# A change to a kernel

A Trainium2 kernel in raw Bass. Each change is traced through the code before it is run; then its result is given, and at the end why.

## The inputs

From the reference program:

~~~python
D_MODEL = 1024
BATCH = 1
SEQ = 512
DEPTH = 1
N_MEM = 256
GDN_HEADS = 8
GDN_DK = 128
GDN_DV = 128
GDN_KW = GDN_HEADS * GDN_DK
GDN_VW = GDN_HEADS * GDN_DV
SHORT_CONV = 4
CHUNK = 64
CONV_CH = D_MODEL
CONV_WIDTH = 31
XATTN_HEADS = 4
XATTN_HD = D_MODEL // XATTN_HEADS
D_FF = 2816
QKV_W = 2 * GDN_KW + GDN_VW
IN_SIZES = (QKV_W, GDN_VW, GDN_HEADS, GDN_HEADS, 2 * CONV_CH, 2 * D_MODEL)
IN_WIDTH = QKV_W + GDN_VW + 2 * GDN_HEADS + 2 * CONV_CH + 2 * D_MODEL
DN_ALPHA = (2 * DEPTH) ** 0.25
DN_BETA = (8 * DEPTH) ** -0.25
LN_EPS = 1e-5
RMS_EPS = 1e-6
_first_inputs = first_inputs
_narrow_inputs = first_inputs
D_MIX = 2 * D_MODEL
SSD_WIDTH = D_MIX // 2
SSD_HEAD_DIM = 64
SSD_HEADS = SSD_WIDTH // SSD_HEAD_DIM
SSD_GROUPS = 2
SSD_HPG = SSD_HEADS // SSD_GROUPS
SSD_STATE = 128
SSD_CONV = 5
SSD_CHUNK = 64
XBC_WIDTH = SSD_WIDTH + 2 * SSD_GROUPS * SSD_STATE
HG_WIDTH = D_MIX - SSD_WIDTH
HG_EXPAND = 128
HG_HEADS = HG_WIDTH // HG_EXPAND
HG_DK = HG_EXPAND
def setup_inputs(seed=0):
    out = dict(first_inputs(seed))
    for name, value in second_inputs(seed + 1).items():
        if name != "x":
            out[name + "_2"] = value
    for name, value in third_inputs(seed + 2).items():
        if name != "x":
            out[name + "_3"] = value
    return out
def setup_inputs(seed=0):
    import zlib
    import numpy as np
    out = dict(_drawn_inputs(seed))
    spreads = {}
    factors = {'d_skip_2': 62.518, 'e_sgu_ln_b_3': 2.696}
    for name, (base, spread) in spreads.items():
        noise = np.random.default_rng([zlib.crc32(name.encode()), seed]).standard_normal(out[name].shape)
        drawn = base * np.exp(spread * noise) if base else spread * noise
        out[name] = __import__('jax').numpy.asarray(drawn.astype(out[name].dtype))
    for name, factor in factors.items():
        out[name] = (out[name] * factor).astype(out[name].dtype)
    return out
~~~

## The kernel

This version passes the check below. Parts that the changes do not touch are left out, as marked.

~~~python
import math
from contextlib import ExitStack
from itertools import zip_longest
import concourse.bass as bass
from concourse import mybir
F32 = mybir.dt.float32
U32 = mybir.dt.uint32
ALU = mybir.AluOpType
ACT = mybir.ActivationFunctionType
AX = mybir.AxisListType.X
MUL, ADD, SUB, MAX, MIN = ALU.mult, ALU.add, ALU.subtract, ALU.max, ALU.min
TOK = 512
NT = 4
D = 1024
# ... lines 15 to 20 stand in the diff
          ("b_conv_out", 8), ("ln2_g", 8), ("ln2_b", 8), ("ln3_g", 8), ("ln3_b", 8),
          ("ln4_g", 8), ("ln4_b", 8), ("ada_b_2", 48), ("norm_mix_w_2", 8), ("norm_mlp_w_2", 8),
          ("conv_w_2", 60), ("conv_b_2", 12), ("ssd_norm_w_2", 8), ("hg_lower_bounds_2", 16),
          ("hg_norm_w_2", 1), ("final_norm_w_2", 8), ("e_norm_g_3", 8), ("e_conv_w_3", 24),
          ("e_sgu_ln_g_3", 8), ("e_sgu_ln_b_3", 8), ("o_norm_g_3", 8), ("o_mu_3", 50),
# ... lines 26 to 37 left out
        self.dry, self.at, self.count = True, {}, {}
# ... lines 39 to 44 left out
        self.at[step] = (sem, self.count[sem.name])
        return sem
class Counting:
    def op(self, *args, **kwargs):
# ... lines 49 to 62 stand in the diff
        if name == "dve":
            self.pick, self.recip, self.scan = eng.copy_predicated, eng.reciprocal, eng.tensor_tensor_scan
            self.reduce = eng.tensor_reduce
    def wait_ge(self, sem, value):
        if sem is not None and self.seen.get(sem.name, 0) < value:
            self.seen[sem.name] = value
            self.e.wait_ge(sem, value)
    def inc(self, sem, *step):
        self.at.add(sem, 1, step)
        self.latest = self.at.at[step]
        return sem
    def also(self, *step):
        self.at.at[step] = self.latest
# ... lines 76 to 90 left out
        before = self.user.get(k)
# ... lines 92 to 100 left out
    def __init__(self, name, W, c0, nf, nk, X, ready, tok=False):
        self.name, self.W, self.c0, self.nf, self.nk, self.X, self.ready = name, W, c0, nf, nk, X, ready
# ... lines 103 to 112 left out
def staggered(gens, between=iter(()), n=0):
    active = []
    gens = list(gens)
    while gens or active:
        if gens:
            active.append(gens.pop(0))
        active = [g for g in active if next(g, True) is None]
        for _ in range(n):
            next(between, None)
def c3(a):
    return a.rearrange("p (c b) -> p c b", b=128)
def assemble(nc, ctx, io, out):
    at = Marks()
    def sb(name, shape):
        return ctx.enter_context(nc.sbuf_tensor(name, shape, F32))
    sem = {}
# ... lines 129 to 139 left out
    T = [sb(f"tmp{i}", [128, 516])[:, :] for i in range(8)]
    t512 = [t[:, 0:TOK] for t in T]
# ... lines 142 to 150 left out
    def const(name):
        i = CONSTS.index(name)
# ... lines 153 to 155 left out
    def prow(name):
        o = 0
        for n, k in ROWS:
            if n == name:
# ... lines 160 to 165 stand in the diff
        for q in ENGINES:
            if ("fence", q, *step) in at.at:
                e.wait_ge(*at("fence", q, *step))
# ... lines 169 to 173 left out
    def pe_pair(pe, g, j):
        s, m, n = sem["pe", "dense"], min(2, g.nf - j), g.X.ap.shape[2]
        into = [banks.take(g.name, j + f) for f in range(m)]
        for kg in range(0, g.nk, 8):
            kk = min(8, g.nk - kg)
# ... lines 179 to 181 left out
            for f in range(m):
# ... lines 183 to 185 left out
                for k in range(kk):
                    pe.wait_ge(*at(*g.ready, kg + k))
# ... lines 188 to 213 left out
    def pe_tok(pe, g, ncols):
        s = sem["pe", "dense"]
        for j in range(0, ncols, 256):
# ... lines 217 to 220 left out
            for t in range(g.X.ap.shape[2] // 128):
# ... lines 222 to 224 left out
                for k in range(g.nk):
                    pe.wait_ge(*at(*g.ready, k))
# ... lines 227 to 230 left out
    def sp_weights(sp):
        for (g, j, kg), slot, before in weights.order:
# ... lines 233 to 235 left out
            if before:
                sp.wait_ge(*at("w used", before[0].name, *before[1:]))
# ... lines 238 to 240 left out
            else:
                kk, m = min(8, g.nk - kg), min(2, g.nf - j)
# ... lines 243 to 248 left out
    def pe_sum(pe, name, aps, ready, lhsT=None):
        b, before = banks.take(*name)
        if before:
            pe.wait_ge(*at("out", *before))
        for k, a in enumerate(aps):
            pe.wait_ge(*at(*ready[k]))
            i = pe.mm(PS[b][:, 0:a.shape[1]], ones if lhsT is None else lhsT, a, start=k == 0, stop=k == len(aps) - 1)
        i.then_inc(pe.inc(sem["pe", "norm"], "mm", *name), 1)
    def pe_squares(pe, name, nt):
        b, before = banks.take("squares", name)
        if before:
            pe.wait_ge(*at("out", *before))
        for k in range(nt):
            pe.wait_ge(*at("square", name, k))
            pe.mm(PS[b], ones, t512[1 + k % 3], start=k == 0, stop=k == nt - 1).then_inc(
                pe.inc(sem["pe", "norm"], "mm", "squares", name, k), 1)
    def act_squares(a, name, X, ready, nt):
        for k in range(nt):
            a.wait_ge(*at(*ready, k))
# ... lines 268 to 316 stand in the diff
                v.tt(out(k), X(k), t512[4], MUL).then_inc(v.inc(s, "scaled", name, k), 1)
            else:
                v.stt(out(k), X(k), scale(k), t512[4], MUL, MUL).then_inc(v.inc(s, "rms", name, k), 1)
    def pe_head_norm(pe, name, i):
# ... lines 321 to 327 stand in the diff
        if i >= 4:
# ... lines 329 to 347 stand in the diff
        for j in range(1, taps):
            v.wait_ge(*at("tap", j - 1, *step))
# ... lines 350 to 355 stand in the diff
        a.wait_ge(*at("exp", name))
        a.act(tmp, tmp, ACT.Ln, bias=1.0).then_inc(a.inc(s, "log", name), 1)
    X = mem(0, 8)
    io_ = io
    H1 = mem(4096, 22)
    def ffn_gemms(name, n, ready):
        return (Gemm(name + " g", io_[f"ffn{n}_wg"], 0, 22, 8, X, ready),
                Gemm(name + " u", io_[f"ffn{n}_wu"], 0, 22, 8, X, ready),
                Gemm(name + " d", io_[f"ffn{n}_wd"], 0, 8, 22, H1, ("out", name + " u")))
    def pe_ffn(pe, name, n, ready):
        g, u, d = ffn_gemms(name, n, ready)
# ... lines 367 to 371 left out
    def act_ffn(a, name, before):
        s = sem["act", "dense"]
        after(a, *before)
        for f in range(22):
            a.wait_ge(*at("mm", name + " g", f))
            a.act(H1(f), bank(name + " g", f), ACT.Silu).then_inc(a.inc(s, "out", name + " g", f), 1)
# ... lines 378 to 386 left out
    def dve_residual(v, name, ready):
        for f in range(8):
            v.wait_ge(*at(*ready, f))
# ... lines 390 to 396 left out
    def pe_inverse(pe, s, name, x, MT, Dm, DT, fwd, n=4):
        h, halves, one = inv_parts(fwd)
        def transposed(step, src, ready):
# ... lines 400 to 402 left out
            pe.wait_ge(*at(*ready))
# ... lines 404 to 497 left out
    Yc, Q = mem(25840, 8), mem(4096, 24)
# ... lines 499 to 505 left out
    O1 = View(Q.ap[:, 0:8, :])
# ... lines 507 to 520 left out
    def act_mod(a):
# ... lines 522 to 525 left out
        def out(f, b):
            a.wait_ge(*at("mm", "mod", f))
            a.act(md[:, f:f + 1], b, ACT.Identity, bias=par("ada_b_2", f)).then_inc(a.inc(s, "out", "mod", f), 1)
        yield from out_gemm(G_mod, out)
    def dve_mod(v):
        s = sem["dve", "mod"]
        yield from out_gemm(G_mod, None)
        v.wait_ge(*at("out", "mod", 47))
# ... lines 534 to 536 left out
    def pe_mixers(pe):
# ... lines 538 to 544 left out
        mod = pe_gemm(pe, G_mod)
# ... lines 546 to 557 left out
    def act_mixers(a):
        s = sem["act", "conv"]
# ... lines 560 to 565 left out
        for f in range(8):
            for i in range(3):
# ... lines 568 to 573 left out
                a.copy(src[:, 3:515], bank(f"qkv{f}", i)).then_inc(a.inc(s, "out", f"qkv{f}", i), 1)
                a.wait_ge(*at("conv4", q))
                a.act(Q(q), t512[q % 4], ACT.Silu).then_inc(a.inc(s, "q", q), 1)
            if f % 2:
                for i in range(2):
                    a.wait_ge(*at("mm", f"gc{f // 2}", i))
                    a.act(GC(f - 1 + i), bank(f"gc{f // 2}", i), ACT.Sigmoid).then_inc(
# ... lines 581 to 587 stand in the diff
            a.wait_ge(*at("mm", "ab", t, 0))
            a.copy(ab[:, t, :], bank("ab", t, 0)[:, 0:16]).then_inc(a.inc(s, "out", "ab", t, 0), 1)
        a.wait_ge(*at("dt in"))
        act_softplus(a, s, "gdn dt", gl, ab_tmp)
        a.act(g_al, prow("gdn_a_log"), ACT.Exp).then_inc(a.inc(s, "gdn a"), 1)
        a.wait_ge(*at("out", "ab", 3, 0))
        a.act(be, ab[:, :, 8:16], ACT.Sigmoid).then_inc(a.inc(s, "beta"), 1)
        act_gdn(a, mod)
        s = sem["act", "gdn"]
        after(a, "gdn")
# ... lines 598 to 604 stand in the diff
        a.fence("mix")
    def dve_mixers(v):
        s = sem["dve", "conv"]
        after(v, "ln1")
        v.fill(Cp.ap[:, :, 0:30], 0.0).then_inc(v.inc(s, "cp pad"), 1)
        for i in range(4):
            v.fill(pad4[i][:, 0:3], 0.0).then_inc(v.inc(s, "pads", i), 1)
# ... lines 612 to 615 left out
        for f in range(8):
            for i in range(3):
# ... lines 618 to 621 left out
                dve_conv(v, s, ("conv4", q), t512[q % 4], pad4[q % 4], 4, lambda j: par("gdn_conv_qkv", 24 * j + q))
            v.wait_ge(*at("out", "glu lin", f))
            v.wait_ge(*at("cp pad"))
            dve_conv(v, s, ("conv31", f), Yc(f), Cp(f), 31, lambda j: par("conv_dw_w", 8 * j + f),
# ... lines 626 to 632 stand in the diff
            v.stt(YC(f), bank("conv out", f), par("b_conv_out", f), GC(f), ADD, MUL).then_inc(
                v.inc(s, "out", "conv out", f), 1)
        v.fence("conv out")
        v.wait_ge(*at("out", "ab", 3, 0))
        v.tt(gl, ab[:, :, 0:8], mid(prow("gdn_dt_bias"), 4), ADD).then_inc(v.inc(s, "dt in"), 1)
        v.wait_ge(*at("log", "gdn dt"))
# ... lines 639 to 642 left out
        dve_gdn(v, mod)
        s = sem["dve", "gdn"]
        def gated(h, r):
            v.stt(O1(h), O1(h), par("gdn_norm_g"), r, MUL, MUL).then_inc(v.inc(s, "o normed", h), 1)
# ... lines 647 to 653 stand in the diff
            v.tt(GA(f), GA(f), bank("gdn out", f), MUL).then_inc(v.inc(s, "out", "gdn out", f), 1)
            v.wait_ge(*at("out", "gdn out", f))
            v.tt(YC(f), YC(f), GA(f), ADD).then_inc(v.inc(s, "mixed", f), 1)
        dve_residual(v, "mix", x1)
        v.fence("mix")
# ... lines 659 to 667 left out
    def pe_gdn_prepare(pe, c):
# ... lines 669 to 680 left out
        b, before = banks.take("gdn e", c)
# ... lines 682 to 688 left out
        for half in range(2):
            for kind in range(4):
# ... lines 691 to 693 left out
                for i in range(4):
                    h = 4 * half + i
                    o = PS[b][:, i * 128:(i + 1) * 128]
                    if kind < 2:
                        pe.wait_ge(*at("q normed", h))
                        pe.wait_ge(*at("q normed", 8 + h))
                        t = pe.mm(o, Q.ap[:, 8 + h, ts_], Q.ap[:, (8 if kind == 0 else 0) + h, ts_], start=True, stop=True)
                    else:
                        f = (8 if kind == 2 else 16) + h
                        pe.wait_ge(*(at("q normed", f) if f < 16 else at("q", f)))
# ... lines 704 to 830 left out
    def act_gdn_steps(a, c):
        s = sem["act", "gdn"]
        ts_ = slice(c * 128, (c + 1) * 128)
        for half in range(2):
# ... lines 835 to 838 left out
            a.copy(vn_at.ap[:, hs, :], c3(bank("gdn vn", c, half))).then_inc(a.inc(s, "out", "gdn vn", c, half), 1)
            yield
            a.wait_ge(*at("mm", "gdn o", c, half))
            a.copy(O1.ap[:, hs, ts_], c3(bank("gdn o", c, half))).then_inc(a.inc(s, "out", "gdn o", c, half), 1)
# ... lines 843 to 846 left out
    def dve_gdn_steps(v, c):
# ... lines 848 to 850 left out
        for half in range(2):
# ... lines 852 to 863 left out
            if c < NT - 1:
# ... lines 865 to 875 left out
                v.also("out", "gdn ds", c, half)
# ... lines 877 to 884 left out
    def pe_gdn(pe, mod):
        staggered([pe_head_norm(pe, "qk", i) for i in range(16)], mod, 3)
        run(mod)
        pe.fence("gdn norms")
# ... lines 889 to 895 stand in the diff
        gdn_rounds(a, act_gdn_prepare, act_gdn_steps)
    def dve_gdn(v, mod):
# ... lines 898 to 904 stand in the diff
        gdn_rounds(v, dve_gdn_prepare, dve_gdn_steps)
    M = mem(33856, 8, 256)
# ... lines 907 to 912 left out
    G_xq = Gemm("xq", io["w_xq"], 0, 8, 8, X, ("ln", "ln2"))
    G_xo = Gemm("xo", io["w_xo"], 0, 8, 8, O2, ("out", "xo in"))
    def pe_xattn(pe):
# ... lines 916 to 944 left out
        for f in range(8):
# ... lines 946 to 952 left out
            m.then_inc(pe.inc(s, "mm", "xo in", f), 1)
# ... lines 954 to 1005 left out
    Y2 = mem(8448, 16)
# ... lines 1007 to 1163 left out
    def act_ssd(a):
        s = sem["act", "ssd"]
        after(a, "ffn2")
        for f in range(12):
# ... lines 1168 to 1172 left out
            a.copy(src[:, 2:514], bank("xbc", f)).then_inc(a.inc(s, "out", "xbc", f), 1)
            V, k = conv5(f)
            a.wait_ge(*at("conv5", f))
            a.act(V(k), t512[f % 4], ACT.Silu, bias=par("conv_b_2", f)).then_inc(a.inc(s, "xbc", f), 1)
        for t in range(NT):
            a.wait_ge(*at("mm", "dt", t, 0))
            a.copy(s_raw[:, t, :], bank("dt", t, 0)[:, 0:16]).then_inc(a.inc(s, "out", "dt", t, 0), 1)
        a.act(s_an, prow("a_log_2"), ACT.Exp).then_inc(a.inc(s, "ssd a"), 1)
# ... lines 1181 to 1195 left out
        for d in range(2):
            for n, c in enumerate(ssd_order(d)):
# ... lines 1198 to 1201 left out
                a.act(Ex, bank("ssd e", d, c)[:, 0:48], ACT.Exp).then_inc(a.inc(s, "out", "ssd e", d, c), 1)
                for q in range(4):
                    a.wait_ge(*at("mm", "ssd w", d, c, q))
                    a.act(W.ap[:, 4 * q:4 * q + 4, :], c3(bank("ssd w", d, c, q)), ACT.Exp).then_inc(
                        a.inc(s, "out", "ssd w", d, c, q), 1)
                a.fence("ssd", d, n)
        after(a, "ssd", 1, 3)
        for f in range(8):
# ... lines 1210 to 1216 stand in the diff
        for i in range(4):
            v.fill(pad5[i][:, 0:2], 0.0).then_inc(v.inc(s, "pad5", i), 1)
            v.fill(pad5[i][:, 514:516], 0.0).then_inc(v.inc(s, "pads5", i), 1)
        for f in range(12):
# ... lines 1221 to 1223 left out
            dve_conv(v, s, ("conv5", f), t512[f % 4], pad5[f % 4], 5, lambda j: par("conv_w_2", 12 * j + f))
        v.wait_ge(*at("out", "dt", 3, 0))
        for d in range(2):
            v.tt(s_dt[d], s_raw, mid(prow("dt_bias_2")[:, 16 * d:16 * d + 16], 4), ADD).then_inc(
                v.inc(s, "dt raw", d), 1)
            v.wait_ge(*at("log", ("ssd dt", d)))
# ... lines 1230 to 1244 left out
        for d in range(2):
            incl, rest, msk = ssd_masks(d)
            for n, c in enumerate(ssd_order(d)):
# ... lines 1248 to 1265 left out
                for g in range(2):
# ... lines 1267 to 1279 left out
                    if n < NT - 1:
# ... lines 1281 to 1291 left out
                        v.also("out", "ssd ds", d, c, g)
                v.fence("ssd", d, n)
        for f in range(8):
            v.wait_ge(*at("out", "z2", f))
            v.wait_ge(*at("mm", "ssd ytp", f))
# ... lines 1297 to 1303 stand in the diff
    HB = mem(21264, 1, 96).ap[:, 0, :]
    HV, HQ, KH, LF = mem(17168, 4, 1024), mem(21392, 8), mem(25488, 2), mem(26512, 2)
    Pf = [mem(27536 + 516 * i, 4, 129).ap for i in range(2)]
# ... lines 1307 to 1335 left out
        b, before = banks.take("hg kt", i)
# ... lines 1337 to 1342 left out
    def act_hg_prepare(a, i):
# ... lines 1344 to 1347 left out
        if h % 2 == 0:
            def out(f, b):
# ... lines 1350 to 1352 left out
                a.copy(LF(f % 2), b).then_inc(a.inc(s, "out", G_hf[d].name, f), 1)
# ... lines 1354 to 1359 left out
        a.act(q, q, ACT.Exp, scale=-1.0).then_inc(a.inc(s, "hg exp", i), 1)
        yield
        a.wait_ge(*at("hg exp", i))
        a.act(q, q, ACT.Ln, bias=1.0).then_inc(a.inc(s, "hg ln", i), 1)
# ... lines 1364 to 1368 left out
        a.act(r, q, ACT.Identity, bias=hcol(48, i)).then_inc(a.inc(s, "hg r", i), 1)
        yield
        a.wait_ge(*at("hg r", i))
        a.act(q, r, ACT.Abs, bias=hcol(64, i)).then_inc(a.inc(s, "hg abs 2", i), 1)
        a.wait_ge(*at("hg abs 2", i))
        a.act(q, q, ACT.Exp, scale=-1.0).then_inc(a.inc(s, "hg exp 2", i), 1)
        yield
        a.wait_ge(*at("hg exp 2", i))
        a.act(q, q, ACT.Ln, bias=1.0).then_inc(a.inc(s, "hg ln 2", i), 1)
# ... lines 1378 to 1442 left out
        b, before = banks.take("hg a", i)
# ... lines 1444 to 1543 left out
    def act_hg_chain(a, i):
# ... lines 1545 to 1547 left out
        if i < 8:
            a.wait_ge(*at("mm", "hg o", i))
            a.copy(Y2(8 + i), bank("hg o", i)).then_inc(a.inc(sem["act", "hgrn"], "out", "hg o", i), 1)
        yield
    def dve_hg_chain(v, i):
        s, h, k2 = sem["dve", "hgrn"], i % 8, i % 2
        S = SR[k2]
        for n, c in enumerate(hg_order(i)):
            if n < NT - 1:
# ... lines 1557 to 1567 left out
                v.also("out", "hg ds", i, n)
            elif i >= 8:
                v.wait_ge(*at("out", "hg o", h))
                v.wait_ge(*at("mm", "hg o", i))
                v.tt(Y2(8 + h), Y2(8 + h), bank("hg o", i), ADD).then_inc(v.inc(s, "out", "hg o", i), 1)
            yield
    def pe_hgrn(pe):
# ... lines 1575 to 1577 left out
        staggered([pe_head_norm(pe, "hg", h) for h in range(8)])
        run(pe_gemm(pe, G_hg))
    def act_hgrn(a):
# ... lines 1581 to 1586 stand in the diff
        a.wait_ge(*at("hg bounds", 8))
        a.act(HB[:, 48:64], HB[:, 32:48], ACT.Ln).then_inc(a.inc(s, "hg bounds", 9), 1)
        for j in range(0, 1024, 256):
            for t in range(NT):
                a.wait_ge(*at("mm", "hv", t, j))
                a.copy(HV.ap[:, t, j:j + 256], bank("hv", t, j)[:, 0:256]).then_inc(a.inc(s, "out", "hv", t, j), 1)
        for f in range(8):
# ... lines 1594 to 1600 stand in the diff
                a.wait_ge(*at("y2", 8 + f - 4))
            a.wait_ge(*at("mm", "hg gate", f))
            a.act(t512[2 * (f % 4)], bank("hg gate", f), ACT.Silu).then_inc(a.inc(s, "out", "hg gate", f), 1)
# ... lines 1604 to 1606 left out
    def dve_hgrn(v):
# ... lines 1608 to 1611 left out
        for i in range(2):
            v.fill(Pf[i][:, :, 0:1], 0.0).then_inc(v.inc(s, "hg p0", i), 1)
        v.wait_ge(*at("hg bounds", 1))
        v.recip(HB[:, 16:32], HB[:, 0:16]).then_inc(v.inc(s, "hg bounds", 2), 1)
# ... lines 1616 to 1620 left out
        v.ts(HB[:, 16:32], HB[:, 0:16], 1e-30, 2.0 ** 50, MAX, MUL).then_inc(v.inc(s, "hg bounds", 5), 1)
        v.ts(HB[:, 32:48], HB[:, 0:16], -1.0, 1.0, MUL, ADD).then_inc(v.inc(s, "hg bounds", 8), 1)
        v.wait_ge(*at("hg bounds", 6))
        v.ts(HB[:, 16:32], HB[:, 16:32], -50 * math.log(2.0), None, ADD).then_inc(v.inc(s, "hg bounds", 7), 1)
        v.wait_ge(*at("hg bounds", 7))
        v.wait_ge(*at("hg bounds", 9))
        v.ts(HB[:, 64:80], HB[:, 16:32], -1.0, None, MUL).then_inc(v.inc(s, "hg bounds"), 1)
# ... lines 1628 to 1634 stand in the diff
            v.tt(Y2(8 + f), Y2(8 + f), t512[2 * (f % 4)], MUL).then_inc(v.inc(s, "y2", 8 + f), 1)
    e_in = io["e_w_in_3"]
    H3 = mem(4096, 8)
    Y3, V3, U3 = mem(8192, 16), mem(16384, 8), mem(20480, 2)
# ... lines 1639 to 1641 left out
    G_even = {n: Gemm("even " + n, e_in, k * D, 8, 8, H3, ("rms", "even"))
              for n, k in (("x", 0), ("b", 1), ("c", 2), ("z", 3), ("u", 4), ("v", 5), ("s", 6))}
    G_eout = Gemm("even out", io["e_w_out_3"], 0, 8, 16, Y3, ("y3",))
    def pe_even(pe):
        s = sem["pe", "even"]
        input_here("sgu")
# ... lines 1648 to 1653 left out
        for f in range(8):
# ... lines 1655 to 1657 left out
            pe.wait_ge(*at("ln", "sgu", f))
            for c in range(NT):
                t = pe.tp(PS[b][:, c * 128:(c + 1) * 128], V3.ap[:, f, c * 128:(c + 1) * 128], ident)
            t.then_inc(pe.inc(s, "mm", "sgu tp", f), 1)
# ... lines 1662 to 1664 left out
            pe.wait_ge(*at("sgu weights"))
            pe.wait_ge(*at("out", "sgu tp", f))
            for c in range(NT):
                t = pe.mm(PS[b][:, c * 128:(c + 1) * 128], t512[f][:, c * 128:(c + 1) * 128], GW(f), start=True, stop=True)
            t.then_inc(pe.inc(s, "mm", "sgu", f), 1)
# ... lines 1670 to 1672 left out
    def act_even(a):
        s = sem["act", "even"]
        act_rms(a, "even", X, x3)
# ... lines 1676 to 1682 stand in the diff
                if f > 3:
                    a.wait_ge(*at("conv3", f - 4))
                a.wait_ge(*at("mm", "even x", f))
                a.copy(pad3[j // 2 % 2].ap[:, f % 2, 1:513], bank("even x", f)).then_inc(
                    a.inc(s, "out", "even x", f), 1)
            for f in (j, j + 1):
                if f > 1:
                    a.wait_ge(*at("y3", f - 2))
                a.wait_ge(*at("mm", "even z", f))
                a.act(U3(f % 2), bank("even z", f), ACT.Silu).then_inc(a.inc(s, "out", "even z", f), 1)
        for f in range(8):
            a.wait_ge(*at("mm", "sgu tp", f))
            a.copy(t512[f], bank("sgu tp", f)).then_inc(a.inc(s, "out", "sgu tp", f), 1)
        for f in range(8):
            a.wait_ge(*at("y3", 6 + f if f < 2 else 8 + f - 2))
            a.wait_ge(*at("mm", "even s", f))
            a.act(U3(f % 2), bank("even s", f), ACT.Silu).then_inc(a.inc(s, "out", "even s", f), 1)
# ... lines 1700 to 1706 stand in the diff
        for j in range(0, 8, 2):
            src = pad3[j // 2 % 2]
            for f in (j, j + 1):
                x = src.ap[:, f % 2, 1:513]
                v.wait_ge(*at("out", "even x", f))
                v.wait_ge(*at("mm", "even c", f))
                v.tt(x, x, bank("even c", f), MUL).then_inc(v.inc(s, "out", "even c", f), 1)
                v.wait_ge(*at("out", "even c", f))
                dve_conv(v, s, ("conv3", f), Y3(f), src(f % 2), 3, lambda i: par("e_conv_w_3", 8 * i + f))
            for f in (j, j + 1):
                v.wait_ge(*at("conv3", f))
                v.wait_ge(*at("mm", "even b", f))
                v.tt(Y3(f), Y3(f), bank("even b", f), MUL).then_inc(v.inc(s, "out", "even b", f), 1)
            for f in (j, j + 1):
                v.wait_ge(*at("out", "even b", f))
                v.wait_ge(*at("out", "even z", f))
                v.tt(Y3(f), Y3(f), U3(f % 2), MUL).then_inc(v.inc(s, "y3", f), 1)
        v.wait_ge(*at("sgu bias"))
        for f in range(8):
            v.wait_ge(*at("mm", "sgu", f))
            v.tt(c3(Y3(8 + f)), c3(bank("sgu", f)), mid(GB(f), 4), ADD).then_inc(v.inc(s, "out", "sgu", f), 1)
        for f in range(8):
            v.wait_ge(*at("out", "sgu", f))
            v.wait_ge(*at("mm", "even u", f))
            v.tt(Y3(8 + f), Y3(8 + f), bank("even u", f), MUL).then_inc(v.inc(s, "out", "even u", f), 1)
        for f in range(8):
            v.wait_ge(*at("out", "even u", f))
            v.wait_ge(*at("out", "even s", f))
            v.tt(Y3(8 + f), Y3(8 + f), U3(f % 2), MUL).then_inc(v.inc(s, "y3", 8 + f), 1)
        for f in range(8):
            v.wait_ge(*at(*x3, f))
            v.wait_ge(*at("mm", "even out", f))
            v.tt(X(f), X(f), bank("even out", f), ADD).then_inc(v.inc(s, "out", "even out", f), 1)
# ... lines 1740 to 1850 left out
    r_x = [mem(33330 + 512 * i, 1)(0) for i in range(2)]
# ... lines 1852 to 1857 left out
    t_sg, t_al, t_kk, t_rs, t_k, t_r, t_v = (t512[i] for i in (0, 1, 6, 7, 5, 0, 2))
# ... lines 1859 to 1878 left out
    def pe_rw_products(pe, i):
        s, ft, d, u = sem["pe", "rwkv"], i // 2, i % 2, i % 2
# ... lines 1881 to 1899 left out
        for k, (src, ready) in enumerate(((t_v, ("rw v", i)), (FM(2), ("rw f3", i)), (FM(3), ("rw f4", i)))):
# ... lines 1901 to 1903 left out
            pe.wait_ge(*at(*ready))
# ... lines 1905 to 1920 left out
    def act_rw_products(a, i):
        s, ft, d, u = sem["act", "rwkv"], i // 2, i % 2, i % 2
# ... lines 1923 to 1928 left out
        a.act(t_sg, bank("rw w", i), ACT.Sigmoid, bias=par("o_w0_3", 8 * d + ft)).then_inc(
# ... lines 1930 to 1932 left out
        a.act(t_al, bank("rw a", i), ACT.Sigmoid, bias=par("o_a0_3", 8 * d + ft)).then_inc(
            a.inc(s, "out", "rw a", i), 1)
        yield
        yield
# ... lines 1937 to 1942 stand in the diff
        a.act(u3(s3), tot, ACT.Exp, scale=-C0).then_inc(a.inc(s, "rw s3", i), 1)
        yield
        a.wait_ge(*at("rw pc", i))
        a.act(t_ep, t_pc, ACT.Exp, scale=-C0).then_inc(a.inc(s, "rw ep", i), 1)
        a.act(t_en, t_pc, ACT.Exp, scale=C0).then_inc(a.inc(s, "rw en", i), 1)
# ... lines 1948 to 1950 left out
        act_shifted(a, s, ("rw k", i), t_k, 8 + ft, d)
        yield
        a.wait_ge(*at("rw kk raw", i))
# ... lines 1954 to 1960 stand in the diff
        yield
        act_shifted(a, s, ("rw r", i), t_r, ft, d)
        yield
        yield
        act_shifted(a, s, ("rw v", i), t_v, 16 + ft, d)
# ... lines 1966 to 1969 left out
        for k in range(3):
            a.wait_ge(*at("mm", "rw tp", i, k))
            a.copy(VK(k), bank("rw tp", i, k)).then_inc(a.inc(s, "out", "rw tp", i, k), 1)
# ... lines 1973 to 1975 left out
    def dve_rw_products(v, i):
        s, ft, d, u = sem["dve", "rwkv"], i // 2, i % 2, i % 2
# ... lines 1978 to 2000 left out
        dve_shifted(v, s, ("rw k", i), t_k, 8 + ft, d)
# ... lines 2002 to 2004 left out
            after(v, "rw", i - 2)
        v.ts(FM(0), t_k, par("o_k_k_3", ft), None, MUL).then_inc(v.inc(s, "rw kk raw", i), 1)
# ... lines 2007 to 2014 stand in the diff
        v.wait_ge(*at("rw kk", i))
        v.wait_ge(*at("out", "rw a", i))
        v.tt(FM(3), FM(0), t_al, MUL).then_inc(v.inc(s, "rw b", i), 1)
        v.ts(t_al, t_al, par("o_k_a_3", ft), om(50 + ft), MUL, ADD).then_inc(v.inc(s, "rw al", i), 1)
# ... lines 2019 to 2032 left out
        v.stt(t_k, t_k, par("o_r_k_3", ft), t_r, MUL, MUL).then_inc(v.inc(s, "rw kr", i), 1)
# ... lines 2034 to 2040 left out
        else:
            v.tt(t_kk, bank("rw bonus", i), t_v, MUL).then_inc(v.inc(s, "out", "rw bonus", i), 1)
            v.wait_ge(*at("out", "rw bonus", i))
            v.tt(bon, bon, t_kk, ADD).then_inc(v.inc(s, "rw bonus", ft), 1)
# ... lines 2045 to 2054 left out
    def pool_rwkv(p):
        after(p, "p")
        for i in range(16):
            if i > 1:
                after(p, "rw", i - 2)
            for k in range(8):
                p.fill(MSs[i % 2][k // 4](k % 4), 0.0).then_inc(p.inc(sem["pool", "rwkv"], "rw zero", i, k), 1)
    def pe_rw_steps(pe, i):
        s, ft, d, u = sem["pe", "rwkv"], i // 2, i % 2, i % 2
# ... lines 2064 to 2123 left out
    def act_rw_steps(a, i):
        s, ft, d = sem["act", "rwkv"], i // 2, i % 2
# ... lines 2126 to 2129 left out
        for n in range(NT):
            for hd in range(2):
                a.wait_ge(*at("mm", "rw rhs", i, n, hd))
                a.copy(RS[:, 64 * hd:64 * hd + 64], bank("rw rhs", i, n, hd)[:, 0:64]).then_inc(
# ... lines 2134 to 2138 left out
                yield
        if d == 0:
            return
# ... lines 2142 to 2149 stand in the diff
        s1, s2, s3, _ = r_sm[i % 4]
        if i:
            after(v, "rw", i - 1)
        for hd in range(2):
            v.wait_ge(*at("out", "rw ms", i, 4 * hd))
        for _ in zip(*[dve_inverse(v, s, ("rw", i, hd), r_x[hd], MS[hd](0), DI(2 * hd), DI(2 * hd + 1), d == 0)
# ... lines 2156 to 2159 left out
        for n, c in enumerate(ssd_order(d)):
            if n:
                v.wait_ge(*at("rw s", i, n - 1))
                v.ts(RS_S1, RS_S, s1[:, c:c + 1], None, MUL).then_inc(v.inc(s, "rw s in", i, n), 1)
            yield
            v.wait_ge(*at("mm", "rw u", i, n))
            v.ts(RS[:, 128:256], bank("rw u", i, n)[:, 0:128], -1.0, None, MUL).then_inc(v.inc(s, "out", "rw u", i, n), 1)
            yield
            yield
            if n < NT - 1:
                b = bank("rw ds", i, n)[:, 0:64]
                if n:
                    v.ts(RS_S, RS_S, s3[:, c:c + 1], None, MUL).then_inc(v.inc(s, "rw s old", i, n), 1)
# ... lines 2173 to 2175 left out
                else:
                    v.wait_ge(*at("mm", "rw ds", i, n))
                    t = v.ts(RS_S, b, s2[:, c:c + 1], None, MUL)
                t.then_inc(v.inc(s, "rw s", i, n), 1)
                v.also("out", "rw ds", i, n)
                yield
        for hd in range(2):
            yh, b = Y4.ap[H2[hd], ft, :], bank("rw y", i, hd)[H2[hd], :]
# ... lines 2184 to 2186 left out
        if d == 0:
            return
        v.wait_ge(*at("out", "rw y", i, 1))
# ... lines 2190 to 2199 stand in the diff
        v.wait_ge(*at("rw bonus", ft))
        v.stt(Y4(ft), Y4(ft), par("o_lnx_b_3", ft), bon, ADD, ADD).then_inc(v.inc(s, "rw out", ft), 1)
    def pe_rwkv(pe):
# ... lines 2203 to 2215 left out
    def dve_rwkv(v):
# ... lines 2217 to 2219 left out
        v.ts(OM[:, 0:50], mu, -1.0, 1.0, MUL, ADD).then_inc(v.inc(s, "rw mix mu"), 1)
        v.ts(OM[:, 50:58], params[:, PCOL["o_k_a_3"]:PCOL["o_k_a_3"] + 8], -1.0, 1.0, MUL, ADD).then_inc(
            v.inc(s, "rw mix"), 1)
        v.fill(Pc[:, :, 0:1], 0.0).then_inc(v.inc(s, "rw pc pad"), 1)
# ... lines 2224 to 2226 left out
    def sp_input(sp, name):
# ... lines 2228 to 2235 left out
        if name == "sgu":
# ... lines 2237 to 2240 left out
            sp.e.dma_start(GW.ap, io["sguw"]).then_inc(at.add(inputs["sguw"], 16, ("sgu weights",)), 16)
# ... lines 2242 to 2264 left out
    def tensor_program(eng):
# ... lines 2266 to 2268 left out
        pe_ln(pe, "ln1", X, ("out", "ffn1 d"))
        pe.fence("ln1")
        pe_mixers(pe)
        pe_ln(pe, "ln2", X, ("out", "mix"))
        pe_xattn(pe)
        pe_ln(pe, "ln3", X, ("out", "xo"))
        pe_ffn(pe, "ffn2", 2, ("ln", "ln3"))
        pe_ln(pe, "ln4", X, ("out", "ffn2 d"))
        pe_block2(pe)
        pe.fence("b2")
        pe_even(pe)
        pe_odd(pe)
# ... lines 2281 to 2295 stand in the diff
        act_odd(a)
# ... lines 2297 to 2311 stand in the diff
        dve_odd(v)
    def pool_program(eng):
        p = Engine("pool", eng, at)
# ... lines 2315 to 2376 left out
~~~

## The check

Each version is built for the chip and then run in the instruction-level simulator with its race detector on. The run must end, and the outputs must be finite and agree with the reference within bounds. A version can fail by a data race, a semaphore race, a deadlock, NaN or inf, wrong values, a read of memory that it has not written, or a refusal by the build. The simulator fills memory that was never written with NaN and refuses most reads of bytes that still belong to an earlier tile.

## Change 1, to the kernel above

~~~diff
--- before.py
+++ after.py
@@ -15,6 +15,8 @@
 ALPHA = 2.0 ** 0.25
 C0 = math.exp(-0.5)
 LEVELS = [1, 2, 4, 8, 16, 32, 64]
+LN_EXP = "natural_log_exp_and_others"
+EPS = (1e-5, 1e-6, 64e-5)
 ENGINES = ("pe", "act", "dve", "pool")
 PARAMS = [("c_2", 8), ("ln1_g", 8), ("ln1_b", 8), ("gdn_conv_qkv", 96), ("gdn_norm_g", 1),
           ("conv_dw_w", 248), ("conv_dw_b", 8), ("conv_ln_g", 8), ("conv_ln_b", 8),
@@ -49,14 +51,14 @@
         return self
     matmul = transpose = activation = copy = tensor_copy = tensor_tensor = tensor_scalar = op
     scalar_tensor_tensor = copy_predicated = memset = reciprocal = tensor_tensor_scan = op
-    tensor_reduce = dma_start = then_inc = wait_ge = op
+    tensor_reduce = dma_start = then_inc = wait_ge = preload_act_table_set = op
 class Engine:
     def __init__(self, name, eng, at):
         self.name, self.e, self.at, self.seen, self.latest = name, eng, at, {}, (None, 0)
         if name == "pe":
             self.mm, self.tp = eng.matmul, eng.transpose
         elif name == "act":
-            self.act, self.copy = eng.activation, eng.copy
+            self.act, self.copy, self.tables_of = eng.activation, eng.copy, eng.preload_act_table_set
         elif name in ("dve", "pool"):
             self.tt, self.ts, self.stt = eng.tensor_tensor, eng.tensor_scalar, eng.scalar_tensor_tensor
             self.move, self.fill = eng.tensor_copy, eng.memset
@@ -160,6 +162,8 @@
                 return rows[:, o:o + k]
             o += k
     ident, ones = const("ident"), const("ones")
+    eps_sb = sb("eps", [128, len(EPS)])
+    eps_col = lambda x: eps_sb[:, EPS.index(x):EPS.index(x) + 1]
     def bank(*step):
         return PS[banks.of.get(step, 0)]
     def after(e, *step):
@@ -268,49 +272,47 @@
             if k >= 3:
                 a.wait_ge(*at("mm", "squares", name, k - 3))
             a.act(t512[1 + k % 3], X(k), ACT.Square).then_inc(a.inc(sem["act", "norm"], "square", name, k), 1)
-    def act_root(a, name, out):
+    def act_rstd(a, name, out, scale, eps, nt):
+        s = sem["act", "norm"]
+        a.wait_ge(*at("mm", "squares", name, nt - 1))
+        a.tables_of(LN_EXP)
+        a.act(out, bank("squares", name), ACT.Ln, bias=eps_col(eps), scale=scale).then_inc(
+            a.inc(s, "out", "squares", name), 1)
         a.wait_ge(*at("out", "squares", name))
-        a.act(out, out, ACT.Sqrt).then_inc(a.inc(sem["act", "norm"], "root", name), 1)
-    def dve_rstd(v, name, out, scale, eps, nt):
-        s = sem["dve", "norm"]
-        v.wait_ge(*at("mm", "squares", name, nt - 1))
-        v.ts(out, bank("squares", name), scale, eps, MUL, ADD).then_inc(v.inc(s, "out", "squares", name), 1)
-        v.wait_ge(*at("root", name))
-        v.recip(out, out).then_inc(v.inc(s, "rstd", name), 1)
-        v.wait_ge(*at("rstd", name))
+        a.act(out, out, ACT.Exp, scale=-0.5).then_inc(a.inc(s, "rstd", name), 1)
     def pe_ln(pe, name, X, ready):
         pe_sum(pe, ("mean", name), [X(k) for k in range(8)], [(*ready, k) for k in range(8)])
         pe_squares(pe, name, 8)
-    def act_ln(a, name, X, g, bias, func=ACT.Identity):
+    def act_ln(a, name, X, g, bias, eps, func=ACT.Identity):
         s = sem["act", "norm"]
         a.wait_ge(*at("mm", "mean", name))
         a.act(t512[0], bank("mean", name), ACT.Copy, scale=1.0 / D).then_inc(a.inc(s, "out", "mean", name), 1)
         act_squares(a, name, X, ("centred", name), 8)
-        act_root(a, name, t512[4])
+        act_rstd(a, name, t512[4], 1.0 / D, eps, 8)
         for k in range(8):
             a.wait_ge(*at("scaled", name, k))
             a.act(X(k), X(k), func, bias=par(bias, k), scale=par(g, k)).then_inc(a.inc(s, "ln", name, k), 1)
-    def dve_ln(v, name, X, ready, eps):
+    def dve_ln(v, name, X, ready):
         s = sem["dve", "norm"]
         v.wait_ge(*at("out", "mean", name))
         for k in range(8):
             v.wait_ge(*at(*ready, k))
             v.tt(X(k), X(k), t512[0], SUB).then_inc(v.inc(s, "centred", name, k), 1)
-        dve_rstd(v, name, t512[4], 1.0 / D, eps, 8)
+        v.wait_ge(*at("rstd", name))
         for k in range(8):
             v.wait_ge(*at("centred", name, k))
             v.tt(X(k), X(k), t512[4], MUL).then_inc(v.inc(s, "scaled", name, k), 1)
     def act_rms(a, name, X, ready, nt=8, out=None, bias=None, scale=None):
         act_squares(a, name, X, ready, nt)
-        act_root(a, name, t512[4])
+        act_rstd(a, name, t512[4], 1.0 / (128 * nt), 1e-6, nt)
         if bias is not None:
             for k in range(nt):
                 a.wait_ge(*at("scaled", name, k))
                 a.act(out(k), out(k), ACT.Identity, bias=bias(k), scale=scale(k)).then_inc(
                     a.inc(sem["act", "norm"], "rms", name, k), 1)
-    def dve_rms(v, name, X, ready, out, scale=None, eps=1e-6, nt=8):
+    def dve_rms(v, name, X, ready, out, scale=None, nt=8):
         s = sem["dve", "norm"]
-        dve_rstd(v, name, t512[4], 1.0 / (128 * nt), eps, nt)
+        v.wait_ge(*at("rstd", name))
         for k in range(nt):
             v.wait_ge(*at(*ready, k))
             if scale is None:
@@ -321,7 +323,7 @@
         yield
         pe_sum(pe, ("head", name, i), [t512[2 * (i % 4)]], [("head square", name, i)])
         yield
-    def act_head_norm(a, name, i, x, ready):
+    def act_head_norm(a, name, i, x, ready, scale):
         s, q, r = sem["act", "norm"], t512[2 * (i % 4)], t512[2 * (i % 4) + 1]
         for step in ready:
             a.wait_ge(*at(*step))
@@ -329,19 +331,20 @@
             a.wait_ge(*at("mm", "head", name, i - 4))
         a.act(q, x, ACT.Square).then_inc(a.inc(s, "head square", name, i), 1)
         yield
+        a.wait_ge(*at("mm", "head", name, i))
+        if i >= 4:
+            a.wait_ge(*at("head used", name, i - 4))
+        a.act(r, bank("head", name, i), ACT.Ln, bias=eps_col(1e-6), scale=scale).then_inc(
+            a.inc(s, "out", "head", name, i), 1)
         a.wait_ge(*at("out", "head", name, i))
-        a.act(r, r, ACT.Sqrt).then_inc(a.inc(s, "head root", name, i), 1)
-        yield
-    def dve_head_norm(v, name, i, scale, eps, then):
-        s, r = sem["dve", "norm"], t512[2 * (i % 4) + 1]
-        yield
-        v.wait_ge(*at("mm", "head", name, i))
-        v.ts(r, bank("head", name, i), scale, eps, MUL, ADD).then_inc(v.inc(s, "out", "head", name, i), 1)
-        yield
-        v.wait_ge(*at("head root", name, i))
-        v.recip(r, r).then_inc(v.inc(s, "head rstd", name, i), 1)
+        a.act(r, r, ACT.Exp, scale=-0.5).then_inc(a.inc(s, "head rstd", name, i), 1)
+        yield
+    def dve_head_norm(v, name, i, then):
+        yield
+        yield
         v.wait_ge(*at("head rstd", name, i))
-        then(i, r)
+        then(i, t512[2 * (i % 4) + 1])
+        v.also("head used", name, i)
     def dve_conv(v, s, step, out, src, taps, w, bias=None):
         v.ts(out, src[:, 0:TOK], w(0), bias if bias is not None else 0.0, MUL, ADD).then_inc(
             v.inc(s, "tap", 0, *step), 1)
@@ -350,6 +353,7 @@
             v.stt(out, src[:, j:j + TOK], w(j), out, MUL, ADD).then_inc(v.inc(s, "tap", j, *step), 1)
         v.also(*step)
     def act_softplus(a, s, name, x, tmp):
+        a.tables_of(LN_EXP)
         a.act(tmp, x, ACT.Abs).then_inc(a.inc(s, "abs", name), 1)
         a.wait_ge(*at("abs", name))
         a.act(tmp, tmp, ACT.Exp, scale=-1.0).then_inc(a.inc(s, "exp", name), 1)
@@ -581,7 +585,7 @@
                         a.inc(s, "out", f"gc{f // 2}", i), 1)
         mod = act_mod(a)
         run(steps_of(mod, 40))
-        act_ln(a, "conv ln", Yc, "conv_ln_g", "conv_ln_b", ACT.Silu)
+        act_ln(a, "conv ln", Yc, "conv_ln_g", "conv_ln_b", 1e-5, ACT.Silu)
         a.fence("conv out")
         after(a, "conv out")
         for t in range(NT):
@@ -598,7 +602,8 @@
         for f in range(8):
             a.wait_ge(*at("mm", "z", f))
             a.act(Z1(f), bank("z", f), ACT.Silu).then_inc(a.inc(s, "out", "z", f), 1)
-        staggered([act_head_norm(a, "o1", i, O1(i), [("o done", c, i // 4) for c in range(NT)]) for i in range(8)])
+        a.tables_of(LN_EXP)
+        staggered([act_head_norm(a, "o1", i, O1(i), [("o done", c, i // 4) for c in range(NT)], 1.0 / 128) for i in range(8)])
         for f in range(8):
             a.wait_ge(*at("mm", "ga", f))
             a.act(GA(f), bank("ga", f), ACT.Sigmoid).then_inc(a.inc(s, "out", "ga", f), 1)
@@ -626,7 +631,7 @@
                      bias=par("conv_dw_b", f))
         mod = dve_mod(v)
         run(steps_of(mod, 40))
-        dve_ln(v, "conv ln", Yc, ("conv31",), 1e-5)
+        dve_ln(v, "conv ln", Yc, ("conv31",))
         for f in range(8):
             v.wait_ge(*at("out", f"gc{f // 2}", f % 2))
             v.wait_ge(*at("mm", "conv out", f))
@@ -647,7 +652,7 @@
             v.wait_ge(*at("o normed", h))
             v.wait_ge(*at("out", "z", h))
             v.tt(O1(h), O1(h), Z1(h), MUL).then_inc(v.inc(s, "gated", h), 1)
-        staggered([dve_head_norm(v, "o1", i, 1.0 / 128, 1e-6, gated) for i in range(8)])
+        staggered([dve_head_norm(v, "o1", i, gated) for i in range(8)])
         for f in range(8):
             v.wait_ge(*at("out", "ga", f))
             v.wait_ge(*at("mm", "gdn out", f))
@@ -889,7 +894,8 @@
         gdn_rounds(pe, pe_gdn_prepare, pe_gdn_steps)
         input_here("after gdn")
     def act_gdn(a, mod):
-        staggered([act_head_norm(a, "qk", i, Q(i), [("q", i)]) for i in range(16)], mod, 3)
+        a.tables_of(LN_EXP)
+        staggered([act_head_norm(a, "qk", i, Q(i), [("q", i)], 1.0) for i in range(16)], mod, 3)
         run(mod)
         a.fence("gdn norms")
         after(a, "gdn norms")
@@ -898,7 +904,7 @@
         s = sem["dve", "gdn"]
         def scaled(i, r):
             v.stt(Q(i), Q(i), 128 ** -0.5 if i < 8 else 1.0, r, MUL, MUL).then_inc(v.inc(s, "q normed", i), 1)
-        staggered([dve_head_norm(v, "qk", i, 1.0, 1e-6, scaled) for i in range(16)], mod, 3)
+        staggered([dve_head_norm(v, "qk", i, scaled) for i in range(16)], mod, 3)
         run(mod)
         v.fence("gdn norms")
         after(v, "gdn norms")
@@ -1210,7 +1216,7 @@
             a.wait_ge(*at("mm", "z2", f))
             a.act(Z2(f), bank("z2", f), ACT.Silu).then_inc(a.inc(s, "out", "z2", f), 1)
         act_squares(a, "ssd", Z2, ("z2 y",), 8)
-        act_root(a, "ssd", t512[4])
+        act_rstd(a, "ssd", t512[4], 1.0 / 1024, 1e-6, 8)
         a.fence("ssd")
     def dve_ssd(v):
         s = sem["dve", "ssd"]
@@ -1297,7 +1303,7 @@
             v.tt(Z2(f), Z2(f), bank("ssd ytp", f), MUL).then_inc(v.inc(s, "out", "ssd ytp", f), 1)
             v.also("z2 y", f)
         after(v, "ssd", 1, 3)
-        dve_rstd(v, "ssd", t512[4], 1.0 / 1024, 1e-6, 8)
+        v.wait_ge(*at("rstd", "ssd"))
         for k in range(8):
             v.stt(Y2(k), Z2(k), par("ssd_norm_w_2", k), t512[4], MUL, MUL).then_inc(v.inc(s, "y2", k), 1)
         v.fence("ssd")
@@ -1581,6 +1587,7 @@
         s = sem["act", "hgrn"]
         after(a, "ssd")
         a.wait_ge(*at("hg bounds", 0))
+        a.tables_of(LN_EXP)
         a.act(HB[:, 0:16], HB[:, 0:16], ACT.Exp).then_inc(a.inc(s, "hg bounds", 1), 1)
         a.wait_ge(*at("hg bounds", 5))
         a.act(HB[:, 16:32], HB[:, 16:32], ACT.Ln).then_inc(a.inc(s, "hg bounds", 6), 1)
@@ -1594,7 +1601,8 @@
             a.wait_ge(*at("mm", "hq", f))
             a.copy(HQ(f), bank("hq", f)).then_inc(a.inc(s, "out", "hq", f), 1)
         hg_rounds(a, act_hg_prepare, act_hg_levels, act_hg_chain)
-        staggered([act_head_norm(a, "hg", h, Y2(8 + h), [("out", "hg o", 8 + h)]) for h in range(8)])
+        a.tables_of(LN_EXP)
+        staggered([act_head_norm(a, "hg", h, Y2(8 + h), [("out", "hg o", 8 + h)], 1.0 / 128) for h in range(8)])
         for f in range(8):
             a.wait_ge(*at("mm", "head", "hg", 4 + f % 4))
             if f > 3:
@@ -1628,7 +1636,7 @@
         hg_rounds(v, dve_hg_prepare, dve_hg_levels, dve_hg_chain)
         def normed(h, r):
             v.stt(Y2(8 + h), Y2(8 + h), par("hg_norm_w_2"), r, MUL, MUL).then_inc(v.inc(s, "hg normed", h), 1)
-        staggered([dve_head_norm(v, "hg", h, 1.0 / 128, 1e-6, normed) for h in range(8)])
+        staggered([dve_head_norm(v, "hg", h, normed) for h in range(8)])
         for f in range(8):
             v.wait_ge(*at("hg normed", f))
             v.wait_ge(*at("out", "hg gate", f))
@@ -1676,7 +1684,7 @@
         for f in range(8):
             a.wait_ge(*at("mm", "even v", f))
             a.copy(V3(f), bank("even v", f)).then_inc(a.inc(s, "out", "even v", f), 1)
-        act_ln(a, "sgu", V3, "e_sgu_ln_g_3", "e_sgu_ln_b_3")
+        act_ln(a, "sgu", V3, "e_sgu_ln_g_3", "e_sgu_ln_b_3", 1e-5)
         for j in range(0, 8, 2):
             for f in (j, j + 1):
                 a.wait_ge(*at("pad3", j // 2 % 2))
@@ -1700,7 +1708,7 @@
     def dve_even(v):
         s = sem["dve", "even"]
         dve_rms(v, "even", X, x3, H3, scale=lambda k: par("e_norm_g_3", k))
-        dve_ln(v, "sgu", V3, ("out", "even v"), 1e-5)
+        dve_ln(v, "sgu", V3, ("out", "even v"))
         for i in range(2):
             v.fill(pad3[i].ap[:, :, 0:1], 0.0).then_inc(v.inc(s, "pad3 left", i), 1)
             v.fill(pad3[i].ap[:, :, 513:514], 0.0).then_inc(v.inc(s, "pad3", i), 1)
@@ -1937,6 +1945,7 @@
         if i > 3:
             after(a, "rw", i - 4)
         a.wait_ge(*at("rw tail", i))
+        a.tables_of(LN_EXP)
         a.act(u3(s1), mdl if d == 0 else u3(s3), ACT.Exp, scale=-C0).then_inc(a.inc(s, "rw s1", i), 1)
         a.act(u3(s2), u3(s3) if d == 0 else mdl, ACT.Exp, scale=-C0).then_inc(a.inc(s, "rw s2", i), 1)
         a.wait_ge(*at("rw s2", i))
@@ -1954,7 +1963,9 @@
         a.act(t_kk, FM(0), ACT.Square).then_inc(a.inc(s, "rw kk square", i), 1)
         yield
         a.wait_ge(*at("out", "rw kk", i))
-        a.act(t_rs, t_rs, ACT.Sqrt).then_inc(a.inc(s, "rw kk root", i), 1)
+        a.act(t_rs, t_rs, ACT.Ln).then_inc(a.inc(s, "rw kk log", i), 1)
+        a.wait_ge(*at("rw kk log", i))
+        a.act(t_rs, t_rs, ACT.Exp, scale=-0.5).then_inc(a.inc(s, "rw kk rstd", i), 1)
         yield
         yield
         yield
@@ -2007,8 +2018,6 @@
         yield
         v.wait_ge(*at("mm", "rw kk", i))
         v.ts(t_rs, bank("rw kk", i), 1.0, 1e-12, MUL, MAX).then_inc(v.inc(s, "out", "rw kk", i), 1)
-        v.wait_ge(*at("rw kk root", i))
-        v.recip(t_rs, t_rs).then_inc(v.inc(s, "rw kk rstd", i), 1)
         v.wait_ge(*at("rw kk rstd", i))
         v.tt(FM(0), FM(0), t_rs, MUL).then_inc(v.inc(s, "rw kk", i), 1)
         yield
@@ -2142,8 +2151,11 @@
         yield
         a.wait_ge(*at("out", "rw mean", ft))
         a.act(r_x[0], Y4(ft), ACT.Square).then_inc(a.inc(s, "rw centred square", ft), 1)
+        a.wait_ge(*at("mm", "rw var", ft))
+        a.act(r_x[1], bank("rw var", ft), ACT.Ln, bias=eps_col(64e-5), scale=1.0 / 64).then_inc(
+            a.inc(s, "out", "rw var", ft), 1)
         a.wait_ge(*at("out", "rw var", ft))
-        a.act(r_x[1], r_x[1], ACT.Sqrt).then_inc(a.inc(s, "rw root", ft), 1)
+        a.act(r_x[1], r_x[1], ACT.Exp, scale=-0.5).then_inc(a.inc(s, "rw rstd", ft), 1)
     def dve_rw_steps(v, i):
         s, ft, d, u = sem["dve", "rwkv"], i // 2, i % 2, i % 2
         MS, bon = MSs[u], bons[ft % 2]
@@ -2190,10 +2202,6 @@
         v.wait_ge(*at("mm", "rw mean", ft))
         v.stt(Y4(ft), bank("rw mean", ft), -1.0 / 64, Y4(ft), MUL, ADD).then_inc(v.inc(s, "out", "rw mean", ft), 1)
         yield
-        v.wait_ge(*at("mm", "rw var", ft))
-        v.ts(r_x[1], bank("rw var", ft), 1.0 / 64, 64e-5, MUL, ADD).then_inc(v.inc(s, "out", "rw var", ft), 1)
-        v.wait_ge(*at("rw root", ft))
-        v.recip(r_x[1], r_x[1]).then_inc(v.inc(s, "rw rstd", ft), 1)
         v.wait_ge(*at("rw rstd", ft))
         v.stt(Y4(ft), Y4(ft), par("o_lnx_g_3", ft), r_x[1], MUL, MUL).then_inc(v.inc(s, "rw scaled", ft), 1)
         v.wait_ge(*at("rw scaled", ft))
@@ -2281,15 +2289,16 @@
     def scalar_program(eng):
         a = Engine("act", eng, at)
         a.wait_ge(tables, 48)
+        a.wait_ge(*at("eps", len(EPS) - 1))
         act_ffn(a, "ffn1", ("start",))
-        act_ln(a, "ln1", X, "ln1_g", "ln1_b")
+        act_ln(a, "ln1", X, "ln1_g", "ln1_b", 1e-5)
         a.fence("ln1")
         act_mixers(a)
-        act_ln(a, "ln2", X, "ln2_g", "ln2_b")
+        act_ln(a, "ln2", X, "ln2_g", "ln2_b", 1e-5)
         act_xattn(a)
-        act_ln(a, "ln3", X, "ln3_g", "ln3_b")
+        act_ln(a, "ln3", X, "ln3_g", "ln3_b", 1e-5)
         act_ffn(a, "ffn2", ("xattn",))
-        act_ln(a, "ln4", X, "ln4_g", "ln4_b")
+        act_ln(a, "ln4", X, "ln4_g", "ln4_b", 1e-5)
         act_block2(a)
         a.fence("b2")
         act_even(a)
@@ -2297,15 +2306,17 @@
     def vector_program(eng):
         v = Engine("dve", eng, at)
         v.wait_ge(tables, 48)
+        for i, x in enumerate(EPS):
+            v.fill(eps_sb[:, i:i + 1], x).then_inc(v.inc(sem["dve", "norm"], "eps", i), 1)
         dve_ffn(v, "ffn1", ("x0",))
-        dve_ln(v, "ln1", X, ("out", "ffn1 d"), 1e-5)
+        dve_ln(v, "ln1", X, ("out", "ffn1 d"))
         v.fence("ln1")
         dve_mixers(v)
-        dve_ln(v, "ln2", X, ("out", "mix"), 1e-5)
+        dve_ln(v, "ln2", X, ("out", "mix"))
         dve_xattn(v)
-        dve_ln(v, "ln3", X, ("out", "xo"), 1e-5)
+        dve_ln(v, "ln3", X, ("out", "xo"))
         dve_ffn(v, "ffn2", ("ln", "ln3"))
-        dve_ln(v, "ln4", X, ("out", "ffn2 d"), 1e-5)
+        dve_ln(v, "ln4", X, ("out", "ffn2 d"))
         dve_block2(v)
         v.fence("b2")
         dve_even(v)
~~~

### Trace

1. The hunks, in order.
   - Header: `LN_EXP`, `EPS`. `Counting` gains `preload_act_table_set`, and the ACT `Engine` gains `tables_of`.
   - `eps_sb`: new SBUF tensor `[128, 3]` fp32, 12 bytes per partition.
   - `act_root`/`dve_rstd` become `act_rstd`. ACT reads PSUM bank "squares" and writes `t512[4]` by Ln, then Exp. Marks "out squares" and "rstd" move to `act norm`.
   - `act_ln`, `dve_ln`, `act_rms`, `dve_rms`: `eps` moves to the ACT side.
   - Head norms: ACT reads bank "head" and writes `r = t512[2*(i%4)+1]`; new mark "head used".
   - Softplus, GDN, o1, HGRN, rwkv: table preloads and adjusted calls.
   - SSD: `act_rstd` with 1/1024.
   - rwkv kk: Ln and Exp on `t_rs`. rwkv var: ACT reads bank "rw var" and writes `r_x[1]`.
   - Programs: DVE fills eps and ACT waits on it.

2. Eps bytes. `v.fill(eps_sb[:, i:i + 1], x).then_inc(v.inc(sem["dve", "norm"], "eps", i), 1)` runs for i = 0, 1, 2. ACT executes `a.wait_ge(*at("eps", len(EPS) - 1))`, which is eps 2, before `act_ffn`. DVE's queue is strict FIFO, so the third increment covers all three columns. DVE has only `tables` to wait for beforehand, so no cycle arises. `EPS.index(1e-5)`, `1e-6` and `64e-5` all match tuple literals. Each bias is a `[128,1]` SBUF fp32 operand, a form ACTIVATE takes. Growth is 12 bytes and the total cannot be formed from the printed lines.

3. Arithmetic of `act_rstd`. ACTIVATE computes func(scale·in + bias), per the Trainium skill's ScalarE activation page. Ln gives ln(sum·scale + eps), and Exp with scale −0.5 gives its inverse root. Scales against the old calls: ln 1/D, rms 1/(128·nt), ssd 1/1024, "qk" 1.0, "o1" and "hg" 1/128, rw var 1/64 with 64e-5. All equal the removed values. For kk, the retained `v.ts(..., 1.0, 1e-12, MUL, MAX)` keeps the Ln argument at or above 1e-12, giving a finite −27.6 and then at most 1e6, as before. The fp32 squares plus positive eps cannot reach zero or go negative.

4. Same-engine hazards on ACT. The Exp reads what Ln wrote, and in each pair a wait stands between: `at("out", "squares", name)`, `at("out", "head", name, i)`, `at("rw kk log", i)`, `at("out", "rw var", ft)`. The marks come from the Ln's own `then_inc`, so completion is awaited.

5. Does ACT now overwrite `t512[4]` while DVE still reads it? Formerly DVE made the first write.
   - LN: ACT's Ln waits on mm squares 7, behind the ACT square that waited on `("centred", name)` 7. DVE issues centred after any earlier `scaled` reads, and its queue is FIFO. ACT itself also waited on all eight `scaled` of the previous LN.
   - "sgu" after rms "even": DVE's rms reads `t512[4]` while writing H3, and ACT has no direct wait on "rms". However, ACT first waits on `at("mm", "even v", f)`, and `G_even` has ready `("rms", "even")` over k = 0..7. The last rms read is therefore ordered through PE.
   - "conv ln": if pad4 shares T[4..7] (its definition is left out), ACT has waited on `at("conv4", q)` for all q up to 23.
   - "ssd": `after(a, "ssd", 1, 3)` precedes it.
   - The rms after HGRN reuses `t512[4]`, which y2 14 read; the residual rms consumes depends on that y2 through the output product. Those middle lines are left out.

6. Head-norm slot reuse. With i%4, head 4 writes `t512[1]`, which DVE reads for head 0. `if i >= 4: a.wait_ge(*at("head used", name, i - 4))` stands before the Ln. `v.also("head used", name, i)` copies `latest`, set by the `v.inc` inside `then`; each of `scaled`, `gated` and `normed` has exactly one stt with one inc. Head 15 waits on head 11. So the mark names the right instruction.

7. The first four heads have no such wait. "qk": `after(a, "conv out")` precedes. "o1": `after(a, "gdn")` precedes. "hg": Ln 0 waits on mm head hg 0, and PE issues that only after its own HGRN rounds, whose products consumed DVE's level outputs. The left-out level code may use `t512[1]`, but the printed program order places PE's head sums after them.

8. Can "head used" deadlock in `staggered`? Rounds: ACT squares i in round i and does Ln/Exp i in round i+1; PE sums i in round i+1; DVE applies i in round i+2. ACT at head 4 (round 5) needs DVE head 0 (round 2), which needs ACT Exp 0 (round 1). At head 15 (round 16) it needs DVE head 11 (round 13) and ACT round 12. The dependence always points backwards. Yield counts stay at two on both engines, so the three `mod` steps per round land in the same rounds. The old ACT waited on DVE's "out head", which waited on the same mm; the new wait is weaker.

9. PSUM release. PE's next taker waits on `at("out", *before)`. "out squares", "out head" and "out rw var" are now incremented by ACT's Ln, the bank's only reader. DVE no longer touches those banks, so no ACT/DVE collision is added. Each of these semaphores is incremented only by compute instructions of one engine, so no wait can be met by a different increment.

10. Removed DVE waits. `dve_ln` keeps "centred" waits. `dve_rms` keeps `ready`. In "ssd", Z2 was written by DVE, and ACT waited on "z2 y" before squaring, so `at("rstd", "ssd")` covers it. For kk, `at("rw kk rstd", i)` now names the ACT increment and follows DVE's own `v.ts` through "out rw kk". `r_x[1]`: ACT's Ln waits on mm rw var, behind the square that waited on DVE's "out rw mean", which DVE issues after the previous "rw scaled" read. Later inverses start with `after(v, "rw", i - 1)`.

11. `tables_of(LN_EXP)` adds instructions without increments, touching no tensor. The Trainium skill's ScalarE page lists `natural_log_exp_and_others` with exp and ln, and says a load is normally placed before any activation needing one. So a later Silu or Sigmoid is not left with a wrong set. Legality of the preload's string argument is not shown.

12. Forecast. No fault was found. The riskiest new access is ACT's Ln into `r` while DVE may still be reading it, closed by `a.wait_ge(*at("head used", name, i - 4))`; next is `t512[4]` at "sgu", closed by `at("mm", "even v", f)`. Remaining doubt lies in left-out temporaries and the preload call. The version should pass.

Verdict before the run: it passes the check (chance of passing: 87 in 100).

### Result

The version passed the check.

## Why change 1 passed

A near version failed with a data race:

~~~text
RaceCondition: Single-core race (core 0)
WRITE(tmp1) without proper synchronization with prior op READ(tmp1) which is DVE instruction #434, but this WRITE is only synchronized with DVE instructions through #431.
Prior Instruction I-18255 : DVE TensorScalarPtr wait:S[act_norm]>=41 out=[dt.float32@main_set+4096:[[37179, 128], [1, 512]]] in=[dt.float32@main_set+4096:[[37179, 128], [1, 512]], 0.08838834764831845, dt.float32@tmp1_set:[[516, 128], [1, 512]]] op0=AluOpType.mult reverse0=False op1=AluOpType.mult reverse1=False apply_transpose=False is_tensor_scalar_addr=False is_scalar_tensor_tensor=True is_tensor_tensor_scan=False negate_second_output=False  update:S[dve_gdn]++1
[cut]
~~~

From that version to this one:

~~~diff
--- before.py
+++ after.py
@@ -333,4 +333,6 @@
         yield
         a.wait_ge(*at("mm", "head", name, i))
+        if i >= 4:
+            a.wait_ge(*at("head used", name, i - 4))
         a.act(r, bank("head", name, i), ACT.Ln, bias=eps_col(1e-6), scale=scale).then_inc(
             a.inc(s, "out", "head", name, i), 1)
@@ -343,4 +345,5 @@
         v.wait_ge(*at("head rstd", name, i))
         then(i, t512[2 * (i % 4) + 1])
+        v.also("head used", name, i)
     def dve_conv(v, s, step, out, src, taps, w, bias=None):
         v.ts(out, src[:, 0:TOK], w(0), bias if bias is not None else 0.0, MUL, ADD).then_inc(
~~~

The likeliest break is the reuse of the four root tiles. `act_head_norm` sets `r = t512[2 * (i % 4) + 1]`, so head 4 takes head 0's tile, `t512[1]`. In the old kernel DVE wrote that tile with `v.ts` and read it in `then`. The change gives the write to ACT's Ln while the read stays on DVE. The Ln's other wait, `at("mm", "head", name, i)`, concerns PE's sum and says nothing about DVE's read four heads earlier.

The near version lacks the wait on `at("head used", name, i - 4)` and its mark. Its message names DVE's READ of `tmp1`. The factor 0.08838834764831845 is `128 ** -0.5`, and `main_set+4096` is where `Q` begins, so this is `scaled` for "qk" head 0. The unordered WRITE is likely ACT's Ln for head 4, since the writer is cut. It was synchronized only through DVE #431, and the read is #434.

The deciding rule, that engines are ordered only through semaphores, is in the Trainium skill's architecture page, and the message applies it. `v.also("head used", name, i)` takes the increment of the last DVE instruction in `then`, which is at or after the read in DVE's FIFO. No chip run is shown.

The trace in hindsight. The forecast was right. Step 6 decided it, with step 8 against a deadlock. Step 6 is false in "exactly one stt with one inc": `gated` holds an stt with "o normed" and then a tt with "gated", two increments. The mark therefore names the tt. It stays sound, because the tt follows the stt on DVE, and its wait on "out z" is met by Silus that ACT issues before the o1 norms.

Step 5 on pad4, step 5 on the rms after HGRN and step 7 on "hg" rested on left-out lines; step 11 left the preload argument open. The pass settles these for this build and simulator only; chip behaviour is not run.

To carry over. When the write of a rotating temporary moves to another engine while its reader stays, check that the new writer waits on the reader's mark from one rotation earlier; a wait on the producer of its input supplies it only where that producer is itself ordered after the read.
